# A change to a kernel

A Trainium2 kernel in Tile for eight cores. Each change is traced through the code before it is run; then its result is given, and at the end why.

## The inputs

From the reference program:

~~~python
D_MODEL = 2048
BATCH = 1
SEQ = 512
DEPTH = 1
HEAD_DIM = 128
MIX_WIDTH = D_MODEL
A_HEADS = MIX_WIDTH // (2 * HEAD_DIM)
B_HEADS = MIX_WIDTH // (2 * HEAD_DIM)
A_WIDTH = A_HEADS * HEAD_DIM
B_WIDTH = B_HEADS * HEAD_DIM
DIFF_DIM = HEAD_DIM // 2
IN_WIDTH = 3 * A_WIDTH + 3 * B_WIDTH
DILATED_CONFIGS = ((128, 1), (512, 4), (2048, 16))
ROPE_THETA = 500000.0
ROPE_FRACTION = 4
D_FF = ((-(-8 * D_MODEL // 3) + 255) // 256) * 256
Q_BLOCK = 128
RMS_EPS = 1e-6
SUBLN_EPS = 1e-5
NEG_INF = -1e30
kernel_name = 'hybrid_dilated_diff_attn_encoder_block'
_drawn_inputs = setup_float32
def setup_float32(seed: int = 0) -> dict:
    key = jax.random.key(0)
    ks = jax.random.split(key, 11)
    f32 = jnp.float32
    def dense(k, shape):
        return jax.random.normal(k, shape, f32) * (shape[-2] ** -0.5)
    def gain(k, shape):
        return 1.0 + 0.02 * jax.random.normal(k, shape, f32)
    return {
        'x': jax.random.normal(ks[0], (BATCH, SEQ, D_MODEL), f32),
        'norm_attn': gain(ks[1], (DEPTH, D_MODEL)),
        'w_in': dense(ks[2], (DEPTH, D_MODEL, IN_WIDTH)),
        'lambda_qk': 0.1 * jax.random.normal(ks[3], (DEPTH, 4, DIFF_DIM), f32),
        'subln': gain(ks[4], (DEPTH, 2 * DIFF_DIM)),
        'w_out': dense(ks[5], (DEPTH, MIX_WIDTH, D_MODEL)),
        'norm_ffn': gain(ks[6], (DEPTH, D_MODEL)),
        'w_gate': dense(ks[7], (DEPTH, D_MODEL, D_FF)),
        'w_up': dense(ks[8], (DEPTH, D_MODEL, D_FF)),
        'w_down': dense(ks[9], (DEPTH, D_FF, D_MODEL)),
        'norm_final': gain(ks[10], (D_MODEL,)),
    }
def setup_float32(seed=0):
    import zlib
    import numpy as np
    out = dict(_drawn_inputs(seed))
    spreads = {}
    factors = {'norm_attn': 2.67,
     'lambda_qk': 8.0,
     'subln': 5.097,
     'norm_ffn': 4.218,
     'norm_final': 2.864}
    for name, (base, spread) in spreads.items():
        noise = np.random.default_rng([zlib.crc32(name.encode()), seed]).standard_normal(out[name].shape)
        drawn = base * np.exp(spread * noise) if base else spread * noise
        out[name] = __import__('jax').numpy.asarray(drawn.astype(out[name].dtype))
    for name, factor in factors.items():
        out[name] = (out[name] * factor).astype(out[name].dtype)
    return out
def setup_inputs():
    return {k: jnp.asarray(v).astype(jnp.bfloat16) for k, v in setup_float32(0).items()}
~~~

## The kernel

This version passes the check below. Lines that stand in the diff are not repeated here, as marked.

~~~python
import numpy as np
import ml_dtypes
import concourse.bass as bass
from concourse import mybir
from concourse.kernels.custom_comms.mesh import tile_mesh_einops_device
from contextlib import ExitStack
BF = mybir.dt.bfloat16
F32 = mybir.dt.float32
F16 = mybir.dt.float16
U16 = mybir.dt.uint16
ALU = mybir.AluOpType
ACT = mybir.ActivationFunctionType
AX = mybir.AxisListType
ENG = mybir.EngineType
G8 = [list(range(8))]
CORES = ("core_a", "core_b", "hbm")
# ... lines 17 to 22 stand in the diff
        "w_out": (None, None, CORES),
        "norm_ffn": (None, CORES),
        "w_gate": (None, None, CORES),
        "w_up": (None, None, CORES),
        "w_down": (None, None, CORES),
        "norm_final": (CORES,),
    }
def _tables():
    def rope(width, comps):
        rot = width // 4
        inv = 500000.0 ** (-np.arange(0, rot, 2, dtype=np.float32) / rot)
        ang = np.arange(S, dtype=np.float32)[:, None] * inv[None, :].astype(np.float32)
        c, s = np.cos(ang).T, np.sin(ang).T
        r2 = rot // 2
        cos = np.ones((128, S), np.float32)
        sin = np.zeros((128, S), np.float32)
        perm = np.zeros((128, 128), np.float32)
        for k in range(comps):
            b = k * width
            cos[b : b + r2], cos[b + r2 : b + rot] = c, c
            sin[b : b + r2], sin[b + r2 : b + rot] = s, -s
            for i in range(r2):
                perm[b + r2 + i, b + i] = 1.0
                perm[b + i, b + r2 + i] = 1.0
        f = float(width) ** -0.25
# ... lines 48 to 62 stand in the diff
    out = outs[0]
    rope_np, perm_np, logc_np = _tables()
    ident_d = nc.inline_tensor(np.eye(128).astype(ml_dtypes.bfloat16), name="ident_tab")
    rope_d = nc.inline_tensor(rope_np, name="rope_tab")
    perm_d = nc.inline_tensor(perm_np, name="perm_tab")
    logc_d = nc.inline_tensor(logc_np, name="logc_tab")
    pid = nc.sync.partition_id()
    x = ins["x"][0]
    w_in = ins["w_in"][0]
    def after(ins_, dep):
        tc.add_manual_dep(
            ins_.ins,
            dep.ins.name,
            mybir.DependencyInfo(mybir.DependencyClass.Sync, mybir.DependencyReason.DATA),
            reason="pace",
        )
# ... lines 79 to 157 stand in the diff
        ones = pool.tile([128, 128], F32, name="ones")
        nc.vector.memset(ones[:], 1.0)
        ones16 = pool.tile([128, 128], F16, name="ones16")
        nc.vector.memset(ones16[:], 1.0)
        onesb = pool.tile([128, 1], BF, name="onesb")
        nc.vector.memset(onesb[:], 1.0)
        nc.scalar.preload_act_table_set("natural_log_exp_and_others")
        def rsqrt(ss, n, eps, name):
            t = pool.tile(list(ss.shape), F32, name=name + "_m", tag=name + "_m", bufs=2)
            nc.scalar.activation(t[:], ss, ACT.Ln, scale=1.0 / n, bias=eps)
# ... lines 168 to 175 stand in the diff
        hT = qp.tile([128, NK, S], F16, name="hT")
        def make_h(k):
# ... lines 178 to 184 stand in the diff
                nc.scalar.activation(hT[:, k, :], src, ACT.Copy, scale=gaf[:, k : k + 1])
        accq = pst([128, S], F32, "accqB", "acc")
        acck = pst([128, S], F32, "acckB", "acc")
        accv = pst([128, NT, 128], F32, "accvB", "acc")
        def mm_v(acc, w, k):
            for t in range(NT):
                nc.tensor.matmul(
                    acc[:, t, :],
                    hT[:, k, t * 128 : (t + 1) * 128],
                    w[:, k, 2, :],
                    start=k == 0 and t == 0,
# ... lines 196 to 242 stand in the diff
                cost, f = filler.pop(0)
# ... lines 244 to 272 stand in the diff
                if k == 0:
                    accA[2] = pst([128, NT, 128], F32, "accA2", "acc")
# ... lines 275 to 281 stand in the diff
                if head == 1 and j == 0 and r == 0:
                    wo[h] = pst([128, 2, 256], F32, f"wo{h}", "acc")
                return nc.tensor.matmul(
                    wo[h][:, j, :],
                    wo_sb[:, head * 8 + r, j * 128 : (j + 1) * 128],
                    yall[head][h][:, r, :],
                    start=head == 1 and j == 0 and r == 0,
                    stop=head == 0 and j == 1 and r == 7,
                    skip_group_check=True,
                )
            return f
        for i in range(2):
            for k in range(NK):
                filler.append((0.263, mk_qk(i, k)))
        for k in range(NK):
            filler.append((0.263, mk_v(k)))
# ... lines 298 to 440 stand in the diff
        x1T = fp.tile([128, 2, S], F32, name="x1T")
        x1hi = fp.tile([128, 2, S], BF, name="x1hi")
        x1lo = fp.tile([128, 2, S], BF, name="x1lo")
        rbc2 = fp.tile([128, S], F32, name="rbc2")
        identf = fp.tile([128, 128], F32, name="identf")
        nc.vector.tensor_copy(identf[:], ident[:])
        sqT = []
        for h in range(2):
            hs = slice(h * 256, h * 256 + 256)
            hg = fp.tile([128, 2, 256], BF, name="hg", tag="hg", bufs=2)
            for j in range(2):
                for r in range(8):
                    mk_wo(0, h, j, r)()
                nc.vector.scalar_tensor_tensor(
# ... lines 455 to 466 stand in the diff
                        sp[:, tt : tt + 1],
                        sqT[h][:, j, tt * 128 : (tt + 1) * 128],
                        onesb[:],
                        start=tt == 0 and j == 0,
# ... lines 471 to 481 stand in the diff
            for tt in range(2):
# ... lines 483 to 510 stand in the diff
                mine = fp.tile([128, 512 if c < 2 else 384], BF, name="mine", tag=f"mine{c}", bufs=2)
                for i in range(2):
                    if c == 2 and i == 1:
                        gm = gu(h, 2, 128, "acc", "gm")
# ... lines 515 to 524 stand in the diff
                    nc.scalar.activation(sg[0:n], g1[0:n], ACT.Silu)
                    u1 = fp.tile([128, 256], BF, name="u1", tag="u1", bufs=2)
                    nc.vector.tensor_tensor(u1[0:n], u, rbu, ALU.mult)
                    if n == 128:
                        nc.vector.tensor_tensor(mine[:, i * 256 : i * 256 + 256], sg[:], u1[:], ALU.mult)
                    else:
                        for o in range(2):
                            nc.vector.tensor_tensor(
                                mine[o * 64 : o * 64 + 64, 256:384],
                                sg[0:64, o * 128 : o * 128 + 128],
                                u1[0:64, o * 128 : o * 128 + 128],
# ... lines 536 to 562 stand in the diff
                for xx in (x1hi, x1lo):
                    for j in range(2):
                        nc.tensor.matmul(
                            po[tt][:, j * 128 : (j + 1) * 128],
                            xx[:, j, t * 128 : (t + 1) * 128],
                            ident[:],
                            start=False,
                            stop=False,
                            skip_group_check=True,
                        )
                for i in range(5):
# ... lines 574 to 580 stand in the diff
                            stop=i == 4 and r == 7,
                            skip_group_check=True,
                        )
                finish(t, po[tt])
~~~

## The check

Each version is built for the chip and then run in the instruction-level simulator with its race detector on. The run must end, and the outputs must be finite and agree with the reference within bounds. A version can fail by a data race, a semaphore race, a deadlock, NaN or inf, wrong values, a read of memory that it has not written, or a refusal by the build. The simulator fills memory that was never written with NaN and refuses most reads of bytes that still belong to an earlier tile. Tile gives a tile its slot at its first write; tiles of one tag take their slots in the order in which the code first writes them, while other ready work may be reordered; a deadlock over slots is found when the kernel is built.

## Change 1, to the kernel above

~~~diff
--- before.py
+++ after.py
@@ -17,6 +17,7 @@
 S, D, HD, FF = 512, 2048, 128, 704
 NT = S // 128
 NK = D // 128
+TOE = 2 * S - 128
 XS = 16.0
 def input_shard_spec():
     return {
@@ -48,15 +49,13 @@
         return cos * f, sin * f, perm
     ca, sa, pa = rope(128, 1)
     cb, sb, pb = rope(64, 2)
-    i = np.arange(S)
-    dist = np.abs(i[:, None] - i[None, :])
+    dist = np.abs(np.arange(128)[:, None] - np.arange(TOE)[None, :] + (TOE - S))
     cnt = (dist <= 64).astype(np.float64)
     cnt += (dist % 4 == 0) & (dist <= 256)
     cnt += dist % 16 == 0
     logc = np.where(cnt > 0, np.log(np.maximum(cnt, 1)), -1e30).astype(np.float32)
     rope_t = np.stack([ca, sa, cb, sb], 1).astype(np.float16)
     perm = np.stack([pa, pb, np.eye(128)], 1).astype(np.float16)
-    logc = logc.reshape(NT, 128, S).transpose(1, 0, 2).copy()
     return rope_t, perm, logc
 def kernel(tc, ins, outs):
     nc = tc.nc
@@ -79,79 +78,94 @@
     with ExitStack() as es:
         pool = es.enter_context(tc.sbuf_pool(name="pers", bufs=1))
         ps = es.enter_context(tc.psum_pool(name="ps", bufs=1))
-        BUFS = {"acc": 4, "s": 2, "m": 2}
+        BUFS = {"acc": 4, "s": 2}
+        SPLIT = {"pt": 2, "oy": 4}
+        banks = {k: ps.tile([128, 512], F32, name=k) for k in SPLIT}
+        turn = dict.fromkeys(SPLIT, 0)
         def pst(shape, dt, name, tag):
-            return ps.tile(shape, dt, name=name, tag=tag, bufs=BUFS[tag])
+            n = int(np.prod(shape[1:]))
+            if tag in SPLIT:
+                full = banks[tag][:] if dt == F32 else banks[tag][:].bitcast(dt)
+                w = 2048 // mybir.dt.size(dt) // SPLIT[tag]
+                at = turn[tag] * w
+                turn[tag] = (turn[tag] + 1) % SPLIT[tag]
+            else:
+                full = ps.tile([128, 2048 // mybir.dt.size(dt)], dt, name=name, tag=tag, bufs=BUFS[tag])
+                at = 0
+            t = full[0 : shape[0], at : at + n]
+            return t.rearrange("p (a b) -> p a b", a=shape[1]) if len(shape) == 3 else t
         qkv_es = ExitStack()
         qp = qkv_es.enter_context(tc.sbuf_pool(name="qkv", bufs=1))
-        es.enter_context(tc.manual_schedule(engines={ENG.PE, ENG.SP}))
+        es.enter_context(tc.manual_schedule(engines={ENG.PE, ENG.SP, ENG.Activation, ENG.DVE}))
         ident = pool.tile([128, 128], BF, name="ident")
-        nc.sync.dma_start(out=ident[:], in_=ident_d[:, :])
         xc = [qp.tile([128, NT, 256], BF, name="xc", tag="xc", bufs=4) for _ in range(8)]
         xsrc = x.rearrange("(t p) (c d) -> c p t d", p=128, c=8)
         wB = qp.tile([128, NK, 3, 128], BF, name="wB")
         wA = qp.tile([128, NK, 3, 128], BF, name="wA")
-        wv = w_in.rearrange("(c k p) (i h e) -> c p k i h e", c=8, k=2, p=128, i=6, h=8)
-        def load_w(c, k, dst, i0, i1, e0):
+        wv = w_in.rearrange("(k p) (i h e) -> k p i h e", p=128, i=6, h=8)
+        def load_w(k, dst, i0):
             nc.sync.dma_start(
-                out=dst[:, 2 * c + k, e0 : e0 + i1 - i0, :],
-                in_=wv[c, :, k, i0:i1, bass.ds(pid, 1), :].rearrange("p i h e -> p (i h) e"),
+                out=dst[:, k, :, :],
+                in_=wv[k, :, i0 : i0 + 3, bass.ds(pid, 1), :].rearrange("p i h e -> p (i h) e"),
             )
         nc.sync.dma_start(out=xc[0][:], in_=xsrc[0])
+        nc.scalar.dma_start(out=ident[:], in_=ident_d[:, :])
         gn = pool.tile([18, 128], BF, name="gn")
         nc.scalar.dma_start(out=gn[0:16, :], in_=ins["norm_attn"][0].rearrange("(k p) -> k p", p=128))
         nc.scalar.dma_start(out=gn[16:18, :], in_=ins["norm_ffn"][0].rearrange("(k p) -> k p", p=128))
         xs = pool.tile([128, NT, 256], BF, name="xs")
+        rope_t = qp.tile([128, 4, S], F16, name="rope_t")
+        perm = pool.tile([128, 3, 128], F16, name="perm")
+        lamt = pool.tile([128, 4, 64], BF, name="lamt")
+        subg = pool.tile([128, 128], BF, name="subg")
+        gfin = pool.tile([128, 256], BF, name="gfin")
+        logc = qp.tile([128, TOE], F32, name="logc")
+        wo_sb = qp.tile([128, 16, 256], BF, name="wo_sb")
         for c in range(8):
-            for k in range(2):
-                load_w(c, k, wB, 3, 6, 0)
+            load_w(2 * c, wB, 3)
+            load_w(2 * c + 1, wB, 3)
             if c < 7:
                 nc.sync.dma_start(out=xc[c + 1][:], in_=xsrc[c + 1])
             if c == 0:
                 nc.sync.dma_start(
-                    out=xs[:], in_=x.rearrange("(t p) (c d) -> p t c d", p=128, c=8)[:, :, bass.ds(pid, 1), :].rearrange("p t c d -> p (t c) d")
+                    out=xs[:],
+                    in_=x.rearrange("(t p) (c d) -> p t c d", p=128, c=8)[:, :, bass.ds(pid, 1), :].rearrange(
+                        "p t c d -> p (t c) d"
+                    ),
                 )
-        rope_t = qp.tile([128, 4, S], F16, name="rope_t")
-        nc.sync.dma_start(out=rope_t[:], in_=rope_d[:, :, :])
-        perm = pool.tile([128, 3, 128], F16, name="perm")
-        nc.sync.dma_start(out=perm[:], in_=perm_d[:, :, :])
-        lamt = pool.tile([128, 4, 64], BF, name="lamt")
-        nc.sync.dma_start(out=lamt[:], in_=ins["lambda_qk"][0].partition_broadcast(128))
-        subg = pool.tile([128, 128], BF, name="subg")
-        nc.sync.dma_start(out=subg[:], in_=ins["subln"][0].partition_broadcast(128))
-        for i0, i1 in ((0, 2), (2, 3)):
-            for c in range(8):
-                for k in range(2):
-                    load_w(c, k, wA, i0, i1, i0)
-        gfin = pool.tile([128, 256], BF, name="gfin")
+            if c == 5:
+                nc.sync.dma_start(out=rope_t[:], in_=rope_d[:, :, :])
+                nc.sync.dma_start(out=perm[:], in_=perm_d[:, :, :])
+                nc.sync.dma_start(out=lamt[:], in_=ins["lambda_qk"][0].partition_broadcast(128))
+                nc.sync.dma_start(out=subg[:], in_=ins["subln"][0].partition_broadcast(128))
+        for k in range(NK):
+            load_w(k, wA, 0)
+        nc.sync.dma_start(out=logc[:], in_=logc_d[:, :])
         nc.sync.dma_start(out=gfin[:], in_=ins["norm_final"][:].partition_broadcast(128))
-        logc = qp.tile([128, NT, S], F32, name="logc")
-        for h in range(2):
-            nc.sync.dma_start(out=logc[:, 2 * h : 2 * h + 2, :], in_=logc_d[:, 2 * h : 2 * h + 2, :])
-        wo_sb = pool.tile([128, 16, 256], BF, name="wo_sb")
-        for h in (1, 0):
-            nc.sync.dma_start(
-                out=wo_sb[:, 8 * h : 8 * h + 8, :],
-                in_=ins["w_out"][0][1024 * h : 1024 * (h + 1), :].rearrange("(k p) c -> p k c", p=128),
-            )
+        paced = []
+        def load(dst, src):
+            d = nc.sync.dma_start(out=dst, in_=src)
+            if len(paced) >= 3:
+                after(d, paced[-3])
+            paced.append(d)
+        wos = ins["w_out"][0].rearrange("(k p) c -> p k c", p=128)
+        for k in (8, 12, 0, 4):
+            load(wo_sb[:, k : k + 4, :], wos[:, k : k + 4, :])
         wgu_src = {n: ins[n][0].rearrange("(k p) c -> p k c", p=128) for n in ("w_gate", "w_up")}
         wgu = [pool.tile([128, NK, 512], BF, name=f"wgu{c}") for c in range(2)]
         wgu.append(pool.tile([128, NK, 384], BF, name="wgu2"))
         def load_gu(c):
-            r = []
             if c < 2:
-                for n, at in (("w_gate", 0), ("w_up", 256)):
-                    for k in (0, 8):
-                        r.append(nc.sync.dma_start(
-                            out=wgu[c][:, k : k + 8, at : at + 256], in_=wgu_src[n][:, k : k + 8, 256 * c : 256 * c + 256]
-                        ))
+                parts = (("w_gate", 256 * c, 256 * c + 256, 0), ("w_up", 256 * c, 256 * c + 256, 256))
             else:
-                for n, c0, c1, at in (("w_gate", 512, 704, 0), ("w_up", 640, 704, 192), ("w_up", 512, 640, 256)):
-                    for k in (0, 8):
-                        r.append(nc.sync.dma_start(
-                            out=wgu[2][:, k : k + 8, at : at + c1 - c0], in_=wgu_src[n][:, k : k + 8, c0:c1]
-                        ))
-            return r
+                parts = (("w_gate", 512, 704, 0), ("w_up", 640, 704, 192), ("w_up", 512, 640, 256))
+            for n, c0, c1, at in parts:
+                for k in range(0, NK, 4):
+                    load(wgu[c][:, k : k + 4, at : at + c1 - c0], wgu_src[n][:, k : k + 4, c0:c1])
+        load_gu(0)
+        load_gu(1)
+        warm = pool.tile([128, 128], BF, name="warm")
+        nc.vector.memset(warm[:], 0.0)
         epst = pool.tile([128, 2], F32, name="epst")
         nc.vector.memset(epst[:, 0:1], 1e-6)
         nc.vector.memset(epst[:, 1:2], 1e-6 / XS**2)
@@ -168,8 +182,8 @@
             r = pool.tile(list(ss.shape), F32, name=name, tag=name, bufs=2)
             nc.scalar.activation(r[:], t[:], ACT.Exp, scale=-0.5)
             return r
-        gps = pst([128, 18], BF, "gps", "m")
-        nc.tensor.transpose(gps[:], gn[:], ident[0:18, 0:18])
+        gps = pst([128, 18], BF, "gps", "oy")
+        nc.tensor.transpose(gps, gn[:], ident[0:18, 0:18])
         gaf = pool.tile([128, 18], F32, name="gaf")
         nc.vector.tensor_scalar(gaf[:, 0:16], gps[:, 0:16], 1.0 / XS, None, ALU.mult)
         nc.vector.tensor_copy(gaf[:, 16:18], gps[:, 16:18])
@@ -178,7 +192,7 @@
             pt = pst([128, NT, 128], BF, f"xT{k}", "s")
             for t in range(NT):
                 nc.tensor.transpose(pt[:, t, :], xc[k // 2][:, t, (k % 2) * 128 : (k % 2) * 128 + 128], ident[:])
-            src = pt[:].rearrange("p t c -> p (t c)")
+            src = pt.rearrange("p t c -> p (t c)")
             if k % 2 == 0:
                 nc.vector.tensor_scalar(hT[:, k, :], src, gaf[:, k : k + 1], None, ALU.mult)
             else:
@@ -196,47 +210,53 @@
                     stop=k == NK - 1 and t == NT - 1,
                     skip_group_check=True,
                 )
+        ssx = pool.tile([128, NT], F32, name="ssx")
+        sqj = pool.tile([128, 256], BF, name="sqj", bufs=2)
+        ssall = pool.tile([128, 8, NT], F32, name="ssall")
+        ss1 = pool.tile([128, NT], F32, name="ss1")
+        rbc1 = qp.tile([128, S], F16, name="rbc1")
+        dg1 = qp.tile([128, NT, 128], F16, name="dg1")
+        tabs = qp.tile([128, 4, S], F16, name="tabs")
+        lsum = pool.tile([128, 2], F32, name="lsum")
+        ljunk = pool.tile([128, 64], F32, name="ljunk")
+        lexp = pool.tile([128, 2], F32, name="lexp")
+        nlam = pool.tile([128, 1], F32, name="nlam")
+        subgf = pool.tile([128, 128], F32, name="subgf")
+        def mk_tab(i):
+            nc.vector.tensor_tensor(tabs[:, i, :], rope_t[:, i, :], rbc1[:], ALU.mult)
         make_h(0)
         make_h(1)
-        ssx = pool.tile([128, NT], F32, name="ssx")
-        sqj = pool.tile([128, 256], BF, name="sqj", bufs=2)
-        last = None
         for k in range(NK):
-            nc.tensor.matmul(accq[:], wB[:, k, 0, :], hT[:, k, :], start=k == 0, stop=k == NK - 1)
-            nc.tensor.matmul(acck[:], wB[:, k, 1, :], hT[:, k, :], start=k == 0, stop=k == NK - 1)
+            nc.tensor.matmul(accq, wB[:, k, 0, :], hT[:, k, :], start=k == 0, stop=k == NK - 1)
+            nc.tensor.matmul(acck, wB[:, k, 1, :], hT[:, k, :], start=k == 0, stop=k == NK - 1)
             mm_v(accv, wB, k)
             if k + 2 < NK:
                 make_h(k + 2)
-            if k in (2, 3, 4, 5):
-                t = k - 2
-                nc.scalar.activation(sqj[:], xs[:, t, :], ACT.Square, accum_out=ssx[:, t : t + 1])
-        ssall = pool.tile([128, 8, NT], F32, name="ssall")
-        tile_mesh_einops_device(tc, ssall[:], ssx[:], repeat="R p t -> S p R t", replica_groups=G8)
-        ss1 = pool.tile([128, NT], F32, name="ss1")
-        nc.vector.tensor_reduce(ss1[:], ssall[:].rearrange("p r t -> p t r"), AX.X, ALU.add)
-        rs1 = rsqrt(ss1[:], D * XS**2, epst[:, 1:2], "rs1")
-        rbc1 = qp.tile([128, S], F16, name="rbc1")
-        dg1 = qp.tile([128, NT, 128], F16, name="dg1")
-        for t in range(NT):
-            nc.vector.tensor_scalar(dg1[:, t, :], perm[:, 2, :], rs1[:, t : t + 1], None, ALU.mult)
-        rb_ps = pst([128, S], F32, "rb_ps", "m")
-        nc.tensor.matmul(rb_ps[:], ones16[:], dg1[:].rearrange("p t j -> p (t j)"), start=True, stop=True)
-        nc.scalar.copy(rbc1[:], rb_ps[:])
-        tabs = qp.tile([128, 4, S], F16, name="tabs")
-        for i in (2, 3, 0, 1):
-            nc.vector.tensor_tensor(tabs[:, i, :], rope_t[:, i, :], rbc1[:], ALU.mult)
-        lsum = pool.tile([128, 2], F32, name="lsum")
-        ljunk = pool.tile([128, 64], F32, name="ljunk")
-        for i in range(2):
-            nc.vector.tensor_tensor_reduce(
-                ljunk[:], lamt[:, 2 * i, :], lamt[:, 2 * i + 1, :], 1.0, 0.0, ALU.mult, ALU.add, lsum[:, i : i + 1]
-            )
-        lexp = pool.tile([128, 2], F32, name="lexp")
-        nc.scalar.activation(lexp[:], lsum[:], ACT.Exp)
-        nlam = pool.tile([128, 1], F32, name="nlam")
-        nc.vector.scalar_tensor_tensor(nlam[:], lexp[:, 1:2], -0.2, lexp[:, 0:1], ALU.add, ALU.subtract)
-        subgf = pool.tile([128, 128], F32, name="subgf")
-        nc.vector.tensor_scalar(subgf[:], subg[:], 0.8, None, ALU.mult)
+            if k in (2, 3):
+                for t in (2 * k - 4, 2 * k - 3):
+                    nc.scalar.activation(sqj[:], xs[:, t, :], ACT.Square, accum_out=ssx[:, t : t + 1])
+            if k == 3:
+                tile_mesh_einops_device(tc, ssall[:], ssx[:], repeat="R p t -> S p R t", replica_groups=G8)
+            if k == 10:
+                nc.vector.tensor_reduce(ss1[:], ssall[:].rearrange("p r t -> p t r"), AX.X, ALU.add)
+                rs1 = rsqrt(ss1[:], D * XS**2, epst[:, 1:2], "rs1")
+                for t in range(NT):
+                    nc.vector.tensor_scalar(dg1[:, t, :], perm[:, 2, :], rs1[:, t : t + 1], None, ALU.mult)
+            if k == 12:
+                rb_ps = pst([128, S], F32, "rb_ps", "s")
+                nc.tensor.matmul(rb_ps, ones16[:], dg1[:].rearrange("p t j -> p (t j)"), start=True, stop=True)
+                nc.scalar.copy(rbc1[:], rb_ps)
+            if k == 13:
+                mk_tab(2)
+                mk_tab(3)
+            if k == 15:
+                for i in range(2):
+                    nc.vector.tensor_tensor_reduce(
+                        ljunk[:], lamt[:, 2 * i, :], lamt[:, 2 * i + 1, :], 1.0, 0.0, ALU.mult, ALU.add, lsum[:, i : i + 1]
+                    )
+                nc.scalar.activation(lexp[:], lsum[:], ACT.Exp)
+                nc.vector.scalar_tensor_tensor(nlam[:], lexp[:, 1:2], -0.2, lexp[:, 0:1], ALU.add, ALU.subtract)
+                nc.vector.tensor_scalar(subgf[:], subg[:], 0.8, None, ALU.mult)
         filler = []
         def fill(us):
             while filler and us > 0:
@@ -244,29 +264,31 @@
                 f()
                 us -= cost
         v = {h: qp.tile([128, NT, 128], BF, name=f"v{h}") for h in (0, 1)}
-        def evac_v(acc, h):
-            for t in range(NT):
+        def evac_v(acc, h, ts):
+            for t in ts:
                 nc.scalar.activation(v[h][:, t, :], acc[:, t, :], ACT.Copy, scale=rs1[:, t : t + 1])
-        def rope_a(a, head, name):
+        def rope_raw(a, name):
             raw = qp.tile([128, S], F16, name=name + "_raw", tag="raw", bufs=2)
-            nc.scalar.copy(raw[:], a[:])
+            nc.scalar.copy(raw[:], a)
+            return raw
+        def rope_u(raw, head, name):
             u = qp.tile([128, 2, S], F16, name=name + "_u", tag="u", bufs=2)
             for i in range(2):
                 nc.vector.tensor_tensor(u[:, i, :], raw[:], tabs[:, 2 * head + i, :], ALU.mult)
             return u
-        def rope_b(u, head, name):
-            p = pst([128, S], F32, name + "_rot", "s")
-            nc.tensor.matmul(p[:], perm[:, 2, :], u[:, 0, :], start=True, stop=False)
-            nc.tensor.matmul(p[:], perm[:, head, :], u[:, 1, :], start=False, stop=True)
+        def rope_o(u, head, name, tag):
+            p = pst([128, S], F32, name + "_rot", tag)
+            nc.tensor.matmul(p, perm[:, 2, :], u[:, 0, :], start=True, stop=False)
+            nc.tensor.matmul(p, perm[:, head, :], u[:, 1, :], start=False, stop=True)
             o = qp.tile([128, S], F16, name=name)
-            nc.scalar.copy(o[:], p[:])
+            nc.scalar.copy(o[:], p)
             return o
         accA = {}
         def mk_qk(i, k):
             def f():
                 if k == 0:
                     accA[i] = pst([128, S], F32, f"accA{i}", "acc")
-                nc.tensor.matmul(accA[i][:], wA[:, k, i, :], hT[:, k, :], start=k == 0, stop=k == NK - 1)
+                nc.tensor.matmul(accA[i], wA[:, k, i, :], hT[:, k, :], start=k == 0, stop=k == NK - 1)
             return f
         def mk_v(k):
             def f():
@@ -275,7 +297,7 @@
                 mm_v(accA[2], wA, k)
             return f
         yT = {h: [qp.tile([128, 256], BF, name=f"yT{h}{i}") for i in range(2)] for h in (0, 1)}
-        yall = {h: [pool.tile([128, 8, 256], BF, name=f"yall{h}{i}") for i in range(2)] for h in (0, 1)}
+        yall = {h: [qp.tile([128, 8, 256], BF, name=f"yall{h}{i}") for i in range(2)] for h in (0, 1)}
         wo = {}
         def mk_wo(head, h, j, r):
             def f():
@@ -298,143 +320,173 @@
         def small(name, n=1):
             return qp.tile([128, n], F32, name=name, tag="sm" + name, bufs=2)
         def do_T(p):
-            pt = pst([128, NT, 128], BF, "pT", "m")
+            pt = pst([128, NT, 128], BF, "pT", "pt")
             for kb in range(NT):
                 nc.tensor.transpose(pt[:, kb, :], p[:, kb * 128 : (kb + 1) * 128], ident[:])
             return pt
         def do_PV(pts, h):
-            o = pst([128, 128], F32, "o", "m")
+            o = pst([128, 128], F32, "o", "oy")
             for kb in range(NT):
-                nc.tensor.matmul(o[:], pts[:, kb, :], v[h][:, kb, :], start=kb == 0, stop=kb == NT - 1)
+                nc.tensor.matmul(o, pts[:, kb, :], v[h][:, kb, :], start=kb == 0, stop=kb == NT - 1)
             return o
-        def do_Y(y, h, t):
-            yp = pst([128, 128], BF, "ytp", "m")
-            nc.tensor.transpose(yp[:], y[:], ident[:])
-            nc.scalar.copy(yT[h][t // 2][:, (t % 2) * 128 : (t % 2) * 128 + 128], yp[:])
-            if t % 2 == 1:
-                tile_mesh_einops_device(
-                    tc, yall[h][t // 2][:], yT[h][t // 2][:], repeat="R p s -> S p R s", replica_groups=G8
-                )
-        def att_B(t):
-            p, dd = [], []
-            for c in range(2):
-                s = pst([128, S], F32, "sB", "s")
-                nc.tensor.matmul(
-                    s[:], qB[c * 64 : (c + 1) * 64, t * 128 : (t + 1) * 128], kB[c * 64 : (c + 1) * 64, :], start=True, stop=True
-                )
-                nm = small(f"nm{c}")
-                nc.vector.tensor_reduce(nm[:], s[:], AX.X, ALU.max, negate=True)
+        class Att:
+            def __init__(self, h, t):
+                self.h, self.t = h, t
+            def y_out(self):
+                h, t = self.h, self.t
+                yp = pst([128, 128], BF, "ytp", "oy")
+                nc.tensor.transpose(yp, self.y[:], ident[:])
+                nc.scalar.copy(yT[h][t // 2][:, (t % 2) * 128 : (t % 2) * 128 + 128], yp)
+                if t % 2 == 1:
+                    tile_mesh_einops_device(
+                        tc, yall[h][t // 2][:], yT[h][t // 2][:], repeat="R p s -> S p R s", replica_groups=G8
+                    )
+        class AttB(Att):
+            def scores(self):
+                t = self.t
+                self.s = []
+                for c in range(2):
+                    s = pst([128, S], F32, "sB", "s")
+                    cs = slice(c * 64, c * 64 + 64)
+                    nc.tensor.matmul(s, qB[cs, t * 128 : (t + 1) * 128], kB[cs, :], start=True, stop=True)
+                    self.s.append(s)
+            def maxes(self):
+                self.nm = []
+                for c in range(2):
+                    nm = small(f"nm{c}")
+                    nc.vector.tensor_reduce(nm[:], self.s[c], AX.X, ALU.max, negate=True)
+                    self.nm.append(nm)
+                self.p, self.d = [], []
+            def exp(self, c):
                 pc = qp.tile([128, S], BF, name=f"pB{c}", tag=f"pB{c}", bufs=2)
                 dc = small(f"d{c}")
-                nc.scalar.activation(pc[:], s[:], ACT.Exp, bias=nm[:], accum_out=dc[:])
-                p.append(pc)
-                dd.append(dc)
-            yield
-            r1 = small("r1")
-            nc.vector.reciprocal(r1[:], dd[1][:])
-            cc = small("cc")
-            nc.vector.tensor_scalar(cc[:], dd[0][:], r1[:], nlam[:], ALU.mult, ALU.mult)
-            a = qp.tile([128, S], BF, name="aB", tag="aB", bufs=2)
-            nc.vector.scalar_tensor_tensor(a[:], p[1][:], cc[:], p[0][:], ALU.mult, ALU.add)
-            e = small("eB")
-            nc.vector.tensor_scalar(e[:], dd[0][:], dd[0][:], 1e-5, ALU.mult, ALU.mult)
-            pt = do_T(a)
-            pts = qp.tile([128, NT, 128], BF, name="pts", tag="pts", bufs=2)
-            nc.scalar.copy(pts[:], pt[:])
-            yield
-            o = do_PV(pts, 1)
-            ss = small("ssB")
-            jk = qp.tile([128, 128], BF, name="jk", tag="jk", bufs=2)
-            nc.scalar.activation(jk[:], o[:], ACT.Square, accum_out=ss[:])
-            m = rsqrt(ss[:], HD, e[:], "mB")
-            y = qp.tile([128, 128], BF, name="yB", tag="yB", bufs=2)
-            nc.vector.scalar_tensor_tensor(y[:], o[:], m[:], subgf[:], ALU.mult, ALU.mult)
-            yield
-            do_Y(y, 1, t)
-        def att_A(t):
-            s = pst([128, S], F32, "sA", "s")
-            nc.tensor.matmul(s[:], qA[:, t * 128 : (t + 1) * 128], kA[:], start=True, stop=True)
-            sm = qp.tile([128, S], F32, name="smA", tag="smA", bufs=2)
-            mx = small("mxA")
-            nc.vector.tensor_tensor_reduce(sm[:], s[:], logc[:, t, :], 1.0, -3e38, ALU.add, ALU.max, mx[:])
-            nm = small("nmA")
-            nc.vector.tensor_scalar(nm[:], mx[:], -1.0, None, ALU.mult)
-            p = qp.tile([128, S], BF, name="pA", tag="pA", bufs=2)
-            d = small("dA")
-            nc.scalar.activation(p[:], sm[:], ACT.Exp, bias=nm[:], accum_out=d[:])
-            yield
-            r = small("rA")
-            nc.vector.reciprocal(r[:], d[:])
-            pt = do_T(p)
-            pts = qp.tile([128, NT, 128], BF, name="pts", tag="pts", bufs=2)
-            nc.vector.tensor_copy(pts[:], pt[:])
-            yield
-            o = do_PV(pts, 0)
-            y = qp.tile([128, 128], BF, name="yA", tag="yA", bufs=2)
-            nc.vector.tensor_scalar(y[:], o[:], r[:], None, ALU.mult)
-            yield
-            do_Y(y, 0, t)
-        def step(g):
-            next(g, None)
-        uq = rope_a(accq, 1, "qB")
-        uk = rope_a(acck, 1, "kB")
-        evac_v(accv, 1)
-        fill(2.0)
-        qB = rope_b(uq, 1, "qB")
-        kB = rope_b(uk, 1, "kB")
+                nc.scalar.activation(pc[:], self.s[c], ACT.Exp, bias=self.nm[c][:], accum_out=dc[:])
+                self.p.append(pc)
+                self.d.append(dc)
+            def comb(self):
+                d = self.d
+                r1 = small("r1")
+                nc.vector.reciprocal(r1[:], d[1][:])
+                cc = small("cc")
+                nc.vector.tensor_scalar(cc[:], d[0][:], r1[:], nlam[:], ALU.mult, ALU.mult)
+                self.a = qp.tile([128, S], BF, name="aB", tag="aB", bufs=2)
+                nc.vector.scalar_tensor_tensor(self.a[:], self.p[1][:], cc[:], self.p[0][:], ALU.mult, ALU.add)
+                self.e = small("eB")
+                nc.vector.tensor_scalar(self.e[:], d[0][:], d[0][:], 1e-5, ALU.mult, ALU.mult)
+            def trans(self):
+                pt = do_T(self.a)
+                self.pts = qp.tile([128, NT, 128], BF, name="pts", tag="pts", bufs=3)
+                nc.scalar.copy(self.pts[:], pt)
+            def pv(self):
+                self.o = do_PV(self.pts, 1)
+                self.ss = small("ssB")
+                jk = qp.tile([128, 128], BF, name="jk", tag="jk", bufs=2)
+                nc.scalar.activation(jk[:], self.o, ACT.Square, accum_out=self.ss[:])
+                self.m = rsqrt(self.ss[:], HD, self.e[:], "mB")
+            def norm(self):
+                self.y = qp.tile([128, 128], BF, name="yB", tag="yB", bufs=2)
+                nc.vector.scalar_tensor_tensor(self.y[:], self.o, self.m[:], subgf[:], ALU.mult, ALU.mult)
+        class AttA(Att):
+            def scores(self):
+                t = self.t
+                s = pst([128, S], F32, "sA", "s")
+                nc.tensor.matmul(s, qA[:, t * 128 : (t + 1) * 128], kA[:], start=True, stop=True)
+                sm = qp.tile([128, S], F32, name="smA", tag="smA", bufs=2)
+                mx = small("mxA")
+                at = S - 128 - 128 * t
+                nc.vector.tensor_tensor_reduce(sm[:], s, logc[:, at : at + S], 1.0, -3e38, ALU.add, ALU.max, mx[:])
+                nm = small("nmA")
+                nc.vector.tensor_scalar(nm[:], mx[:], -1.0, None, ALU.mult)
+                self.p = qp.tile([128, S], BF, name="pA", tag="pA", bufs=2)
+                self.d = small("dA")
+                nc.scalar.activation(self.p[:], sm[:], ACT.Exp, bias=nm[:], accum_out=self.d[:])
+            def trans(self):
+                pt = do_T(self.p)
+                self.pts = qp.tile([128, NT, 128], BF, name="pts", tag="pts", bufs=3)
+                nc.vector.tensor_copy(self.pts[:], pt)
+                self.r = small("rA")
+                nc.vector.reciprocal(self.r[:], self.d[:])
+            def pv(self):
+                self.o = do_PV(self.pts, 0)
+                self.y = qp.tile([128, 128], BF, name="yA", tag="yA", bufs=2)
+                nc.vector.tensor_scalar(self.y[:], self.o, self.r[:], None, ALU.mult)
+        B = [AttB(1, t) for t in range(NT)]
+        A = [AttA(0, t) for t in range(NT)]
+        def slot_B(n, f):
+            if 0 <= n - 3:
+                B[n - 3].y_out()
+            if n < NT:
+                B[n].scores()
+                B[n].maxes()
+                B[n].exp(0)
+            fill(f[0])
+            if 0 <= n - 2 < NT:
+                B[n - 2].pv()
+            if 0 <= n - 1 < NT:
+                B[n - 1].comb()
+            if n < NT:
+                B[n].exp(1)
+            if 0 <= n - 2 < NT:
+                B[n - 2].norm()
+            fill(f[1])
+            if 0 <= n - 1 < NT:
+                B[n - 1].trans()
+            fill(f[2])
+        raw_q = rope_raw(accq, "qB")
+        raw_k = rope_raw(acck, "kB")
+        u_q = rope_u(raw_q, 1, "qB")
+        u_k = rope_u(raw_k, 1, "kB")
+        fill(1.8)
+        qB = rope_o(u_q, 1, "qB", "s")
+        fill(0.5)
+        kB = rope_o(u_k, 1, "kB", "s")
+        evac_v(accv, 1, range(NT))
+        mk_tab(0)
+        mk_tab(1)
         fill(1.0)
-        gB = [att_B(t) for t in range(NT)]
-        step(gB[0])
-        fill(1.5)
-        ropeA = False
-        for t in range(NT):
-            step(gB[t])
-            if t + 1 < NT:
-                step(gB[t + 1])
-            fill(0.9)
-            step(gB[t])
-            fill(0.9)
-            if not ropeA and len(filler) <= NK:
-                ropeA = True
-                uqA = rope_a(accA[0], 0, "qA")
-                ukA = rope_a(accA[1], 0, "kA")
-            step(gB[t])
-            fill(0.6)
+        slot_B(0, (0.7, 0.7, 0.7))
+        slot_B(1, (0.5, 0.7, 0.6))
+        raw_q = rope_raw(accA[0], "qA")
+        u_q = rope_u(raw_q, 0, "qA")
+        slot_B(2, (0.5, 0.7, 0.6))
+        qA = rope_o(u_q, 0, "qA", "acc")
+        slot_B(3, (0.5, 0.7, 0.6))
+        fill(max(0, len(filler) - NK) * 0.26)
+        raw_k = rope_raw(accA[1], "kA")
+        u_k = rope_u(raw_k, 0, "kA")
+        fill(1.2)
+        kA = rope_o(u_k, 0, "kA", "acc")
+        slot_B(4, (0.5, 0.5, 0.5))
+        A[0].scores()
+        slot_B(5, (0.5, 0.3, 0.3))
+        A[1].scores()
         fill(100)
-        evac_v(accA[2], 0)
-        if not ropeA:
-            uqA = rope_a(accA[0], 0, "qA")
-            ukA = rope_a(accA[1], 0, "kA")
-        qA = rope_b(uqA, 0, "qA")
-        kA = rope_b(ukA, 0, "kA")
+        evac_v(accA[2], 0, range(NT))
         for h in range(2):
             for j in range(2):
                 for r in range(8):
                     filler.append((0.132, mk_wo(1, h, j, r)))
-        gA = [att_A(t) for t in range(NT)]
-        fill(0.4)
-        step(gA[0])
-        step(gA[1])
-        fill(0.4)
+        A[0].trans()
+        slot_B(6, (0, 0, 0))
+        fill(0.5)
         for t in range(NT):
-            step(gA[t])
+            A[t].pv()
             if t + 2 < NT:
-                step(gA[t + 2])
+                A[t + 2].scores()
+            fill(0.5)
+            if t + 1 < NT:
+                A[t + 1].trans()
             fill(0.4)
-            step(gA[t])
-            fill(0.4)
-            step(gA[t])
-        xTp = [pst([128, NT, 128], BF, "xTp", "s") for _ in range(2)]
+            A[t].y_out()
         xT = pool.tile([128, 2, S], BF, name="xT")
         xg2 = pool.tile([128, 2, S], F32, name="xg2")
         for j in range(2):
+            xTp = pst([128, NT, 128], BF, "xTp", "pt")
             for t in range(NT):
-                nc.tensor.transpose(xTp[j][:, t, :], xs[:, t, j * 128 : (j + 1) * 128], ident[:])
-            nc.scalar.copy(xT[:, j, :], xTp[j][:].rearrange("p t c -> p (t c)"))
+                nc.tensor.transpose(xTp[:, t, :], xs[:, t, j * 128 : (j + 1) * 128], ident[:])
+            nc.scalar.copy(xT[:, j, :], xTp.rearrange("p t c -> p (t c)"))
             nc.vector.tensor_scalar(xg2[:, j, :], xT[:, j, :], gaf[:, 16 + j : 17 + j], None, ALU.mult)
         fill(100)
-        for c in range(3):
-            load_gu(c)
         qkv_es.close()
         fp = es.enter_context(tc.sbuf_pool(name="ffn", bufs=1, reuse_waits="tile"))
         h2 = [fp.tile([128, 8, 2, 256], BF, name=f"h2_{i}") for i in range(2)]
@@ -455,12 +507,14 @@
                     hg[:, j, :], wo[h][:, j, :], gaf[:, 16 + j : 17 + j], xg2[:, j, hs], ALU.mult, ALU.add
                 )
             tile_mesh_einops_device(tc, h2[h][:], hg[:], repeat="R p j s -> S p R j s", replica_groups=G8)
-            nc.vector.tensor_tensor(x1T[:, :, hs], wo[h][:], xT[:, :, hs], ALU.add)
+        for h in range(2):
+            hs = slice(h * 256, h * 256 + 256)
+            nc.vector.tensor_tensor(x1T[:, :, hs], wo[h], xT[:, :, hs], ALU.add)
             sq = fp.tile([128, 2, 256], BF, name="sq2", tag="sq2", bufs=2)
             nc.scalar.activation(sq[:], x1T[:, :, hs], ACT.Square)
             sqT.append(sq)
-        def norm2(h):
-            sp = pst([128, 2], F32, "ss2p", "m")
+        def norm2_send(h):
+            sp = pst([128, 2], F32, "ss2p", "oy")
             for tt in range(2):
                 for j in range(2):
                     nc.tensor.matmul(
@@ -471,11 +525,13 @@
                         stop=tt == 1 and j == 1,
                         skip_group_check=True,
                     )
-            ssp = pool.tile([128, 2], F32, name="ssp", tag="ssp", bufs=2)
-            nc.scalar.copy(ssp[:], sp[:])
-            ssa = pool.tile([128, 8, 2], F32, name="ssa", tag="ssa", bufs=2)
+            ssp = fp.tile([128, 2], F32, name="ssp", tag="ssp", bufs=2)
+            nc.scalar.copy(ssp[:], sp)
+            ssa = fp.tile([128, 8, 2], F32, name="ssa", tag="ssa", bufs=2)
             tile_mesh_einops_device(tc, ssa[:], ssp[:], repeat="R p t -> S p R t", replica_groups=G8)
-            ss2 = pool.tile([128, 2], F32, name="ss2", tag="ss2", bufs=2)
+            return ssa
+        def norm2_recv(ssa):
+            ss2 = fp.tile([128, 2], F32, name="ss2", tag="ss2", bufs=2)
             nc.vector.tensor_reduce(ss2[:], ssa[:].rearrange("p r t -> p t r"), AX.X, ALU.add)
             rs2 = rsqrt(ss2[:], D, epst[:, 0:1], "rs2")
             dg = fp.tile([128, 2, 128], F32, name="dg2", tag="dg2", bufs=2)
@@ -483,28 +539,27 @@
                 nc.vector.tensor_scalar(dg[:, tt, :], identf[:], rs2[:, tt : tt + 1], None, ALU.mult)
             return dg
         def bcast2(h, dg):
-            p = pst([128, 256], F32, "rb2", "m")
-            nc.tensor.matmul(p[:], ones[:], dg[:].rearrange("p t j -> p (t j)"), start=True, stop=True)
-            nc.scalar.copy(rbc2[:, h * 256 : h * 256 + 256], p[:])
-        dg2 = [norm2(0), norm2(1)]
-        for j in range(2):
-            nc.scalar.copy(x1hi[:, j, :], x1T[:, j, :])
-            nc.vector.tensor_tensor(x1lo[:, j, :], x1T[:, j, :], x1hi[:, j, :], ALU.subtract)
+            p = pst([128, 256], F32, "rb2", "pt")
+            nc.tensor.matmul(p, ones[:], dg[:].rearrange("p t j -> p (t j)"), start=True, stop=True)
+            nc.scalar.copy(rbc2[:, h * 256 : h * 256 + 256], p)
+        def gu(h, c, off, tag, name):
+            a = pst([128, 256], F32, name, tag)
+            for n in range(NK):
+                nc.tensor.matmul(
+                    a, wgu[c][:, n, off : off + 128], h2[h][:, n // 2, n % 2, :], start=n == 0, stop=n == NK - 1
+                )
+            return a
+        ssa = [norm2_send(0), norm2_send(1)]
+        load_gu(2)
         wd = fp.tile([128, 8, 5, 256], BF, name="wd")
         wd6 = fp.tile([128, 8, 256], BF, name="wd6")
         wds = ins["w_down"][0].rearrange("(r f) c -> f r c", r=8)
         for i in range(5):
-            nc.sync.dma_start(out=wd[:, :, i, :], in_=wds[i * 128 : (i + 1) * 128, :, :])
+            for r in (0, 4):
+                load(wd[:, r : r + 4, i, :], wds[i * 128 : (i + 1) * 128, r : r + 4, :])
         for o in range(2):
-            nc.sync.dma_start(out=wd6[o * 64 : o * 64 + 64, :, :], in_=wds[640:704, :, :])
+            load(wd6[o * 64 : o * 64 + 64, :, :], wds[640:704, :, :])
         actg = [[fp.tile([128, 8, w], BF, name=f"actg{h}{c}") for c, w in enumerate((512, 512, 384))] for h in range(2)]
-        def gu(h, c, off, tag, name):
-            a = pst([128, 256], F32, name, tag)
-            for n in range(NK):
-                nc.tensor.matmul(
-                    a[:], wgu[c][:, n, off : off + 128], h2[h][:, n // 2, n % 2, :], start=n == 0, stop=n == NK - 1
-                )
-            return a
         for h in range(2):
             rb = rbc2[:, h * 256 : h * 256 + 256]
             for c in range(3):
@@ -515,10 +570,12 @@
                         g, u, n, rbu = gm[0:64, :], gm[64:128, :], 64, rb[64:128, :]
                     else:
                         n, rbu = 128, rb
-                        g = gu(h, c, i * 128, "acc", "g")[:]
-                        u = gu(h, c, 256 + i * 128, "s", "u")[:]
-                    if c == 0 and i == 0:
-                        bcast2(h, dg2[h])
+                        g = gu(h, c, i * 128, "acc", "g")
+                        u = gu(h, c, 256 + i * 128, "s", "u")
+                    if h == 0 and c == 0 and i == 0:
+                        dg2 = [norm2_recv(ssa[0]), norm2_recv(ssa[1])]
+                        bcast2(0, dg2[0])
+                        bcast2(1, dg2[1])
                     g1 = fp.tile([128, 256], F32, name="g1", tag="g1", bufs=2)
                     nc.vector.tensor_tensor(g1[0:n], g, rb[0:n, :], ALU.mult)
                     sg = fp.tile([128, 256], BF, name="sg", tag="sg", bufs=2)
@@ -536,27 +593,34 @@
                                 ALU.mult,
                             )
                 tile_mesh_einops_device(tc, actg[h][c][:], mine[:], repeat="R p f -> S p R f", replica_groups=G8)
+                if h == 0 and c == 0:
+                    for j in range(2):
+                        nc.scalar.copy(x1hi[:, j, :], x1T[:, j, :])
+                        nc.vector.tensor_tensor(x1lo[:, j, :], x1T[:, j, :], x1hi[:, j, :], ALU.subtract)
         tc.keep_in_program_order(nc.scalar.preload_act_table_set("natural_log_exp_and_others"))
         def finish(t, po):
             pay = fp.tile([128, 258], U16, name="pay", tag="pay", bufs=2)
             sq = fp.tile([128, 256], BF, name="sq3", tag="sq3", bufs=2)
-            nc.scalar.activation(sq[:], po[:], ACT.Square, accum_out=pay[:, 256:258].bitcast(F32))
-            nc.vector.tensor_tensor(pay[:, 0:256].bitcast(BF), po[:], gfin[:], ALU.mult)
+            nc.scalar.activation(sq[:], po, ACT.Square, accum_out=pay[:, 256:258].bitcast(F32))
+            nc.vector.tensor_tensor(pay[:, 0:256].bitcast(BF), po, gfin[:], ALU.mult)
             fin = fp.tile([128, 8, 258], U16, name="fin", tag="fin", bufs=2)
             tile_mesh_einops_device(tc, fin[:], pay[:], repeat="R p f -> S p R f", replica_groups=G8)
             ss3 = fp.tile([128, 1], F32, name="ss3", tag="ss3", bufs=2)
             nc.vector.tensor_reduce(ss3[:], fin[:, :, 256:258].bitcast(F32).rearrange("p r o -> p (r o)"), AX.X, ALU.add)
             r3 = rsqrt(ss3[:], D, epst[:, 0:1], "r3")
-            o = fp.tile([128, 8, 256], BF, name="o", tag="o", bufs=1)
-            nc.vector.tensor_scalar(o[:], fin[:, :, 0:256].bitcast(BF), r3[:], None, ALU.mult)
-            nc.sync.dma_start(out=out[0, t * 128 : (t + 1) * 128, :], in_=o[:].rearrange("p r f -> p (r f)"))
+            o = fp.tile([128, 8, 256], BF, name="o", tag="o", bufs=2)
+            for r in range(0, 8, 4):
+                nc.vector.tensor_scalar(o[:, r : r + 4], fin[:, r : r + 4, 0:256].bitcast(BF), r3[:], None, ALU.mult)
+                nc.sync.dma_start(
+                    out=out[0, t * 128 : (t + 1) * 128, 256 * r : 256 * r + 1024], in_=o[:, r : r + 4].rearrange("p r f -> p (r f)")
+                )
         for h in range(2):
             po = [pst([128, 256], F32, "po", "acc") for _ in range(2)]
             for r in range(8):
                 for tt in range(2):
                     ks = slice(64 * tt, 64 * tt + 64)
                     nc.tensor.matmul(
-                        po[tt][:], actg[h][2][ks, r, 256:384], wd6[ks, r, :], start=r == 0, stop=False, skip_group_check=True
+                        po[tt], actg[h][2][ks, r, 256:384], wd6[ks, r, :], start=r == 0, stop=False, skip_group_check=True
                     )
             for tt in range(2):
                 t = 2 * h + tt
@@ -574,7 +638,7 @@
                     for r in range(8):
                         at = (i % 2) * 256 + tt * 128
                         nc.tensor.matmul(
-                            po[tt][:],
+                            po[tt],
                             actg[h][i // 2][:, r, at : at + 128],
                             wd[:, r, i, :],
                             start=False,
~~~

### Trace

1. The hunks in order.
 - `TOE = 896`; `logc` becomes one [128, 896] Toeplitz table instead of [128, 4, 512].
 - `pst` now returns APs. Tags "pt" and "oy" are pieces of one persistent PSUM bank each; tag "m" goes away.
 - `manual_schedule` adds Activation and DVE. The `ident` load moves to the scalar queue, `load_w` is re-indexed, and `logc` and `wo_sb` are reordered. `wo_sb` moves from `pool` to `qp`, and paced loads `load` are added.
 - Norm statistics, `rb_ps` and `tabs` 2 and 3 move inside the k loop.
 - Attention becomes classes; `slot_B` drives the `AttB` ones. `yall` moves to `qp`.
 - The FFN part: x1T gets a second loop, `norm2` is split, `load_gu(2)` and `wd` loads are paced, `ssp/ssa/ss2` move to `fp`, and `o` gets bufs=2 with two half stores.

2. Toeplitz. The table is |p - j + 384|. The read is `logc[:, at : at + S]` with at = 384 - 128t, which gives |p + 128t - c|, the required distance. For t=0 the columns are 384..895, and for t=3 they are 0..511; both lie inside 896. The values match.

3. PSUM. acc 4 + s 2 + pt 1 + oy 1 = 8 banks, all of them. Piece sizes for "pt": bf16 w = 1024/2 = 512, and pT uses 4*128 = 512; F32 w = 256, and `rb2` uses 256. For "oy": F32 w = 128 for `o`, bf16 w = 256 for `ytp` (128). No piece overflows.

4. Can a `start` in a shared bank harm another open group? The Trainium skill's PSUM page says that a first matmul clears the written bits of the whole bank in its quadrants, not the data. The four `do_PV` matmuls are issued consecutively, with no other "oy" matmul between them. `ss2p` starts only at tt=0, j=0; column 1 then finds clear bits and overwrites. In `slot_B`, between `pv` and `norm` only `comb` and `exp(1)` run, so `o` is read before a later "oy" write. Bits are safe.

5. Could PE write one piece while ACT or DVE reads another, a bank collision? All pieces are APs of the one tile in `banks[k]`, and Tile serialises two engines on the same bank within a tensor. Both banks are covered by that, including ACT reads against DVE reads.

6. Operands: transposes write bf16 views into PSUM with matching input dtypes; ACT and DVE only read them. `gps` is [128,18] from `gn` [18,128]. Legal.

7. Slot deadlock under program order on four engines. Fill counts: 1.8 gives 7 pops, 0.5 gives 2, 1.0 gives 4, total 13; `slot_B(0)` 3+3+3 → 22; `slot_B(1)` 2+3+3 → 30. accA0 finishes at pop 16, accA1 starts at 17 as the fifth "acc" tile, needing `accq`, which `raw_q` read already. `rope_raw(accA[0])` comes at 30 ≥ 16. `slot_B(2)` → 38; accA2 starts at pop 33 and takes acck's freed slot. The `qA` rotation finds accv's slot freed by `evac_v`. `slot_B(3)` → 46, accA1 was done at 32, and `fill(1.2)` empties the queue before `kA`. Each slot's last reader precedes its reuse.

8. "s" tag: two score tiles per slot, read by `exp(0)` and `exp(1)` before the next slot's `scores`. pB0 (2 bufs): slot n holds n and n-1, and n-2 was read by `comb` in slot n-1. `eB`: `pv` of n-2 reads it before `comb` of n-1 makes the next. `slot_B(4)` to `slot_B(6)`: `y_out` for 1, 2, 3; all indices stay inside 0..3. A loop: at t=0 `A[2].scores` takes pA and dA slots freed by `A[0].trans`. No cycle.

9. xc[7]'s load waits for xc[3], whose last transposes come at iteration k=5. The paced loads written ahead of the k loop wait only on earlier loads. Nothing ahead of the k=3 collective depends on the k=10 block. `rbc1` is written at 12, `tabs` 2 and 3 at 13, 0 and 1 before `rope_u(raw_q, 0, ...)`. Writes precede reads.

10. Do `wo_sb` and `yall`, now in `qp`, outlive `qkv_es.close()`? After the close, `mk_wo(0, h, j, r)()` reads `wo_sb[:, r, ...]` and `yall[0][h]`. Meanwhile `fp` tiles such as `identf`, `h2`, `hg` and `wd` can occupy the same bytes. In the old code both tiles were in `pool`, so this is a new situation. Tile's release per tile depends on all of that tile's accessors, and `fp` is opened with `reuse_waits="tile"`, so a write into reused bytes waits for those reads too. Can that wait be circular? PE's `mk_wo(0, 1, ...)` needs only `wo_sb`, `yall[0][1]` and its accumulator; none comes from DVE work behind `identf` or from `h2`. `yall[0]` was sent before the close. So the wait ends. What remains open is whether the builder accepts an access to a tile after its pool's close; no printed line forbids it.

11. FFN: x1T's second loop still reads `wo` before `gu` takes "acc" slots. `sq2` has 2 bufs for two live tiles. `norm2_recv` and both `bcast2` precede the first use of `rb` at `g1`. `dg2` and `rs2` have 2 bufs for two calls. `x1hi/x1lo` are written in c=0 of h=0, before the `po` matmuls. `o` halves cover r 0..3 and 4..7, columns 0..1023 and 1024..2047. Complete.

12. Weighing: arithmetic, banks, slots and ordering close. The riskiest new access is the read of `wo_sb` and `yall[0]` after `qkv_es.close()`; releases that wait for all accessors, with `reuse_waits="tile"`, close it. If that reading is wrong, the failure would be reuse of bytes or a refusal. The forecast is a pass, with that reservation.

Verdict before the run: it passes the check (chance of passing: 64 in 100).

### Result

The version deadlocked.

~~~text
concourse.bass_interp.DeadlockException: Deadlock detected!
Core 0, ins I-963, BassTilePoolBoundary (release boundary of pool qkv) from kernel.py::490 deadlocked waiting for instruction I-1002, InstMatmult from kernel.py::306 to complete in instruction I-963
Core 0, ins I-963, BassTilePoolBoundary (release boundary of pool qkv) from kernel.py::490 deadlocked waiting for instruction I-1004, InstMatmult from kernel.py::306 to complete in instruction I-963
Core 0, ins I-963, BassTilePoolBoundary (release boundary of pool qkv) from concourse/kernels
~~~

## Trying a fix

Both complete lines of the message name I-963, the release boundary of pool qkv at line 490, which is `qkv_es.close()`. It waits for I-1002 and I-1004, matmuls from line 306, the `nc.tensor.matmul` in `mk_wo`; the third line is cut. The `mk_wo(0, h, j, r)()` calls that follow the close, 32 in all, read `wo_sb` and `yall[0]`. The change moved both tiles from `pool` to `qp`, so the boundary needs readers issued after it, and they likely stand behind it. `reuse_waits="tile"` does not remove that wait. It is enough that every `qp` access precedes the close. Moving the calls does that; returning both tiles to `pool` would undo the change and add 24 KiB beside `fp`. No other printed line after the close reads a `qp` tile.

~~~diff
--- before.py
+++ after.py
@@ -488,4 +488,8 @@
             nc.vector.tensor_scalar(xg2[:, j, :], xT[:, j, :], gaf[:, 16 + j : 17 + j], None, ALU.mult)
         fill(100)
+        for h in range(2):
+            for j in range(2):
+                for r in range(8):
+                    mk_wo(0, h, j, r)()
         qkv_es.close()
         fp = es.enter_context(tc.sbuf_pool(name="ffn", bufs=1, reuse_waits="tile"))
@@ -502,6 +506,4 @@
             hg = fp.tile([128, 2, 256], BF, name="hg", tag="hg", bufs=2)
             for j in range(2):
-                for r in range(8):
-                    mk_wo(0, h, j, r)()
                 nc.vector.scalar_tensor_tensor(
                     hg[:, j, :], wo[h][:, j, :], gaf[:, 16 + j : 17 + j], xg2[:, j, hs], ALU.mult, ALU.add
~~~

All 32 matmuls now precede the boundary in the code, so it waits only for earlier work. Their order on TensorE is unchanged, as are the start and stop flags; both `wo` banks are already open. They need `yall[0]`, whose sends also precede the close. No space is added. Each `hg` now follows all its matmuls, which is harmless. The remaining risk is a second fault in the changed FFN or the pools that this early deadlock hid. Chance of passing: 77 in 100.

The patched version passed the check.

The pass confirms that the 32 matmuls written ahead of the close remove the cycle; the patched version was not run on a chip. The patch cures the fault. In the build's ordering the first `hg` and its send stand behind a boundary that also waits for the h=1 matmuls. "would undo the change" is too wide: it would take back two declarations. The place of the matmuls behind the boundary was not printed.

## Why change 1 failed

The deciding rule, that a pool's release boundary waits also for accesses to its tiles written after the close, comes from the message. In the passing kernel the same close and `reuse_waits="tile"` stood, but both tiles lived in `pool`, so no access to a qkv tile followed the close.

`manual_schedule` now holds PE, SP, Activation and DVE to the written order; PE, which runs the matmuls, and SP were held before the change too. The edge back from the matmuls to the boundary is not printed; likely it is that the boundary precedes them in that order, or, for the matmuls of j=1, that they wait for the DVE instruction that writes `hg` in `fp`.
On a chip. The build stops while the instructions are being ordered, so no program exists and nothing reaches a chip.

The trace in hindsight. Step 10 visited the right place and failed. It wrote "Tile's release per tile depends on all of that tile's accessors" and then "So the wait ends". It tested only whether data could flow back from `identf` or `h2` to PE. Even there its answer, "none comes from DVE work behind `identf`", was false: `mk_wo(0, h, 1, r)` writes the bank of `wo[h]` that the DVE `scalar_tensor_tensor` for j=0 reads, so by the serialising of step 5 it waits for that instruction, which stands behind the `identf` copy in the DVE order and writes `hg` in `fp`. It never asked what the close itself waits for, and treated `reuse_waits="tile"` of the later pool as if it replaced the boundary of qkv.

Step 10 also did not combine the written order that `manual_schedule` keeps with the order of the close and the reads.

Its remaining doubt, "whether the builder accepts an access to a tile after its pool's close", was the right one, but step 12 ranked it as reuse of bytes or a refusal and not a deadlock. The pop counts in step 7 and the slices in step 2 recount correctly.

To carry over. When a change moves a tile into a pool that is closed before the kernel ends, list every access to that tile, read or write, written after the close: the pool's release boundary waits for it, and the access may itself stand behind the boundary, likely through the order that `manual_schedule` keeps or through a tile of the next pool.
